# A change to a kernel

A Trainium2 kernel in Tile for eight cores. Each change is traced through the code before it is run; then its result is given, and at the end why.

## The inputs

From the reference program:

~~~python
D_MODEL = 2048
BATCH = 1
SEQ = 256
DEPTH = 1
D_MIX = D_MODEL
CONV_CH = D_MIX // 4
CONV_WIDTH = 31
MLSTM_HEADS = 4
MLSTM_DH = D_MIX // 8
MLSTM_CH = MLSTM_HEADS * MLSTM_DH
QK_CONV_WIDTH = 4
MLSTM_CHUNK = 128
GM_GROUPS = 4
GM_CH = D_MIX // 4
GM_GROUP_CH = GM_CH // GM_GROUPS
GM_CHUNK = 128
D_FF = 4 * D_MODEL
EPS = 1e-6
IN_SIZES = (CONV_CH, CONV_CH,
            MLSTM_CH, MLSTM_CH, MLSTM_CH, MLSTM_CH,
            MLSTM_HEADS, MLSTM_HEADS,
            GM_CH, GM_CH)
N_IN = sum(IN_SIZES)
IN_SPLITS = tuple(int(s) for s in np.cumsum(IN_SIZES)[:-1])
kernel_name = "hybrid_conv_mlstm_gmlp_trunk"
_first_inputs = setup_float32
_narrow_inputs = setup_float32
~~~

The reference program's inputs, by name, type and shape, before any split over the cores:

~~~text
x: bfloat16 [1, 256, 2048]
ln_mix_g: bfloat16 [1, 2048]
w_in: bfloat16 [1, 2048, 6152]
conv_w: bfloat16 [1, 31, 512]
conv_b: bfloat16 [1, 512]
conv_norm_g: bfloat16 [1, 512]
conv_norm_b: bfloat16 [1, 512]
qk_conv_w: bfloat16 [1, 4, 2048]
qk_conv_b: bfloat16 [1, 2048]
igate_b: bfloat16 [1, 4]
fgate_b: bfloat16 [1, 4]
mlstm_norm_g: bfloat16 [1, 1024]
gm_norm_g: bfloat16 [1, 512]
gm_norm_b: bfloat16 [1, 512]
gm_w: bfloat16 [1, 4, 128, 128]
gm_b: bfloat16 [1, 4, 128]
w_out: bfloat16 [1, 2048, 2048]
ln_mlp_g: bfloat16 [1, 2048]
w_up: bfloat16 [1, 2048, 8192]
w_down: bfloat16 [1, 8192, 2048]
final_g: bfloat16 [2048]
~~~

## The kernel

This version passes the check below. Parts that the changes do not touch are left out, as marked.

~~~python
import numpy as np
import ml_dtypes
from concourse import mybir, bass
from concourse.engine_type import EngineType
from concourse.libnrt import ArmIdentity
from concourse.replica_groups import get_dma_mask_from_physical
BF = mybir.dt.bfloat16
F32 = mybir.dt.float32
A = mybir.AluOpType
ACTF = mybir.ActivationFunctionType
A3 = ("core_a", "core_b", "hbm")
A2 = ("core_a", "core_b")
E3 = ("hbm", "core_a", "core_b")
G8 = [list(range(8))]
EPS = 1e-6
def input_shard_spec():
    return {
        "x": (None, None, "hbm"),
        "ln_mix_g": (None, "hbm"),
        "w_in": (None, "hbm", None),
        "conv_w": (None, None, A3),
        "conv_b": (None, A3),
# ... lines 23 to 36 left out
_CORES = {}
def _core(logical):
    if not _CORES:
        for k in range(128):
            a = ArmIdentity(k, n=128)
            _CORES[a.logical] = a.pa
    return _CORES[logical]
def _tables():
    p = np.arange(128)
    ident = np.eye(128, dtype=np.float32)
    triu = (p[:, None] <= p[None, :]).astype(np.float32)
    e64 = (p[:, None] % 64 == np.arange(64)[None, :]).astype(np.float32)
    blk = (p[:, None] % 16 == p[None, :] % 16).astype(np.float32)
    gsel = (p[:, None] == (p[None, :] // 32) + (p[None, :] // 16) % 2 * 4).astype(np.float32)
    taps = np.zeros((128, 32), np.float32)
    for i in range(16):
        if i:
            taps[2 * i - 1, i] = 0.5
        taps[2 * i, 16 + i] = 0.5
    flags = np.zeros((8, 146), np.float32)
    for r in range(8):
        flags[r, r % 2] = 1.0
        for s in range(8):
            if s // 2 == r // 2:
                flags[r, 2 + s] = 1.0
                gm = flags[r, 18:146].reshape(2, 2, 4, 8)
                gm[:, :, r // 2, s] = 1.0
    flags[:, 10:18] = flags[:, 2:10]
    tb = np.concatenate([ident, e64, triu * 0.5, gsel, blk, taps], axis=1).astype(ml_dtypes.bfloat16)
    return tb, flags
def _slot(e):
    return (e % 4) * 2 + e // 4
def kernel(tc, ins, outs):
    nc = tc.nc
    out = outs[0]
    tb_np, fl_np = _tables()
    tb_d = nc.inline_tensor(tb_np, name="tab_bf")
    fl_d = nc.inline_tensor(fl_np, name="tab_flags")
    ET = mybir.EngineType
    with tc.sbuf_pool(name="sb", bufs=1) as sb, tc.psum_pool(name="pp", bufs=8) as pp:
        def S(shape, dt, name):
            return sb.tile(shape, dt, name=name)
        def PS():
            return pp.tile([128, 512], F32, name="ps")
        V, ACT, PE, POOL, SP = nc.vector, nc.scalar, nc.tensor, nc.gpsimd, nc.sync
        ss_r = S([128, 8, 2], F32, "ss_r")
        gz_r = S([128, 8, 16], F32, "gz_r")
        gg_r = S([128, 2, 128], BF, "gg_r")
        cc_r = S([128, 256], BF, "cc_r")
        q_r = S([128, 2, 260], BF, "q_r")
        k_r = S([128, 2, 256], BF, "k_r")
        v_r = S([128, 2, 256], BF, "v_r")
        o_r = S([128, 2, 256], BF, "o_r")
        st_r = S([128, 8, 24], F32, "st_r")
        ac_r = S([128, 8, 256], BF, "ac_r")
        hb_r = S([128, 8, 256], BF, "hb_r")
        xg_r = [S([128, 8, 256], BF, f"xg_r{m}") for m in range(2)]
        xo_r = [S([128, 256], BF, f"xo_r{t}") for t in range(2)]
        cuts = [[(0, 4)], [(0, 1), (1, 2), (2, 3), (3, 3.5), (3.5, 4)]]
        dz_r = [[S([128, int((b - a) * 512)], BF, f"dz_r{t}_{i}") for i, (a, b) in enumerate(cuts[t])] for t in range(2)]
        fo_r = [[S([128, 4, 256], BF, f"fo_r{t}_{h}") for h in range(2)] for t in range(2)]
        shared = [ss_r, gz_r, gg_r, cc_r, q_r, k_r, v_r, o_r, st_r, ac_r, hb_r] + xg_r + xo_r + sum(dz_r + fo_r, [])
        with tc.collective(replica_groups=G8, shared_outs=[t[:] for t in shared], sems=26) as cc, \
                tc.manual_schedule(engines={ET.PE, ET.Activation, ET.DVE, ET.SP, ET.Pool}):
            sem_i = [0]
            def pair(*xs):
                sems = [cc.sems[sem_i[0] + n] for n in range(len(xs))]
                sem_i[0] += len(xs)
                for arm in tc.SwitchCoreId([EngineType.Pool], n=128):
                    me = arm.logical
                    peer = _core(me - me % 8 + ((me % 8) ^ 1))
                    for sem, (dst, src) in zip(sems, xs):
                        cc.remote_dma(dst, src, remote_sem=sem, pid=peer.pnc, routing_id=peer.rid,
                                      dma_engine_mask=get_dma_mask_from_physical(arm.pa.phys, peer.phys))
                for sem, (dst, src) in zip(sems, xs):
                    cc.wait_inc(sem, 16, acquire=[dst])
            def bcast(dst, src, **kw):
                sem = cc.sems[sem_i[0]]
                sem_i[0] += 1
                inc = cc.remote_dma_broadcast_einops(dst, src, remote_sem=sem, **kw)
                cc.wait_inc(sem, inc, acquire=[dst])
            AG = "R p f -> S p R f"
            SYNC = mybir.DependencyInfo(mybir.DependencyClass.Sync, mybir.DependencyReason.DATA)
            flight = []
            def wload(dst, src, after=None, depth=4):
                i = SP.dma_start(out=dst, in_=src)
                if len(flight) >= depth:
                    tc.add_manual_dep(i.ins, flight[-depth].ins.name, SYNC, reason="bounded prefetch")
                if after is not None:
                    tc.add_manual_dep(i.ins, after.ins.name, SYNC, reason="prefetch behind an exchange")
                flight.append(i)
            tb = S([128, 608], BF, "tb")
            lrow = S([8, 128], BF, "lrow")
            xt = S([128, 2, 1024], BF, "xt")
            ACT.dma_start(out=tb[:, 0:128], in_=tb_d[:, 0:128])
            ACT.dma_start(out=lrow[:], in_=ins["ln_mix_g"][0].rearrange("(a p) -> a p", p=128))
            SP.dma_start(out=xt[:, 0, :], in_=ins["x"][0][0:128, :])
            SP.dma_start(out=xt[:, 1, :], in_=ins["x"][0][128:256, :])
            ACT.dma_start(out=tb[:, 128:608], in_=tb_d[:, 128:608])
            ACT.preload_act_table_set("natural_log_exp_and_others")
            ident = tb[:, 0:128]
            e64 = tb[:, 128:192]
            trih = tb[:, 192:320]
            gsel = tb[0:8, 320:448]
            blk_b = tb[:, 448:576]
            taps = tb[0:31, 576:608]
            w_in = ins["w_in"][0]
            wgt = S([128, 8, 8], BF, "wgt")
            wg = S([128, 8, 256], BF, "wg")
            wc = S([128, 8, 256], BF, "wc")
            wq = S([128, 8, 256], BF, "wq")
            wk = S([128, 8, 256], BF, "wk")
            wv = S([128, 8, 256], BF, "wv")
            wo = S([128, 8, 256], BF, "wo")
            pid = nc.sync.partition_id()
            head = (pid >> 1).with_bounds(max_val=3)
            half = pid & 1
            def pieces(dst, off, n):
                src = w_in[:, bass.ds(off, n)].rearrange("(j p) c -> p j c", p=128)
                if n == 256:
                    return [(dst[:, b * 4:b * 4 + 4, :], src[:, b * 4:b * 4 + 4, :]) for b in range(2)]
                return [(dst, src)]
            own = pid * 64
            oth = (head * 128 + (1 - half) * 64).with_bounds(max_val=448)
            fl = S([128, 146], F32, "fl")
            qkr = S([4, 2, 256], BF, "qkr")
            cwr = S([31, 64], BF, "cwr")
            gb = S([128, 2], BF, "gb")
            brow = S([1, 576], BF, "brow")
            gmw = S([128, 128], BF, "gmw")
            prow = S([3, 128], BF, "prow")
            lnp = S([128, 4, 64], BF, "lnp")
            mg = S([128, 256], BF, "mg")
            small = [
                (qkr[:], ins["qk_conv_w"][0].rearrange("t (s f) -> t s f", s=2)[:, :, bass.ds(head * 256, 256)]),
                (cwr[:], ins["conv_w"][0]),
                (gb[:, 0:1], ins["igate_b"][0:1, :].broadcast_to([128, 1])),
                (gb[:, 1:2], ins["fgate_b"][0:1, :].broadcast_to([128, 1])),
                (brow[:, 512:576], ins["conv_b"][0:1, :]),
                (brow[:, 0:512].rearrange("o (s f) -> o s f", s=2),
                 ins["qk_conv_b"].rearrange("o (s f) -> o s f", s=2)[:, :, bass.ds(head * 256, 256)]),
                (gmw[:], ins["gm_w"][0, 0]),
                (prow[0:1, :], ins["gm_b"][0]),
            ] + [(lnp[:, q, :], ins[n][0:1, :].broadcast_to([128, 64]))
                 for q, n in ((2, "gm_norm_g"), (3, "gm_norm_b"), (0, "conv_norm_g"), (1, "conv_norm_b"))] + [
                (mg[:], ins["mlstm_norm_g"][0:1, :].broadcast_to([128, 256])),
                (prow[1:3, :], ins["ln_mlp_g"][0].rearrange("(a p) -> a p", p=128)),
            ]
            big = (pieces(wg[:, :, 128:192], 5128 + oth, 64) + pieces(wg[:, :, 192:256], 5640 + oth, 64)
                   + pieces(wg[:, :, 0:64], 5128 + own, 64) + pieces(wg[:, :, 64:128], 5640 + own, 64)
                   + pieces(wc[:, :, 128:192], oth, 64) + pieces(wc[:, :, 192:256], 512 + oth, 64)
                   + pieces(wc[:, :, 0:64], own, 64) + pieces(wc[:, :, 64:128], 512 + own, 64)
                   + pieces(wk[:], 2048 + head * 256, 256) + pieces(wv[:], 3072 + head * 256, 256)
                   + pieces(wo[:], 4096 + head * 256, 256))
            for p_ in pieces(wq[:], 1024 + head * 256, 256):
                wload(*p_)
            SP.dma_start(out=fl[:], in_=fl_d[bass.ds(pid, 1), :].broadcast_to([128, 146]))
            SP.dma_start(out=wgt[:], in_=w_in[:, 5120:5128].rearrange("(j p) c -> p j c", p=128))
            for n in range(max(len(small), len(big))):
                if n < len(small):
                    SP.dma_start(out=small[n][0], in_=small[n][1])
                if n < len(big):
                    wload(*big[n])
            w_out = ins["w_out"][0]
            wo_ac = S([128, 8, 256], BF, "wo_ac")
            wo_hb = S([128, 8, 256], BF, "wo_hb")
            wload(wo_ac[0:64], w_out[0:512, :].rearrange("(r p) c -> p r c", p=64))
            wload(wo_ac[64:128], w_out[1536:2048, :].rearrange("(r p) c -> p r c", p=64))
            x_own = S([128, 2, 256], BF, "x_own")
            SP.dma_start(out=x_own[:], in_=ins["x"][0][:, bass.ds(head * 256, 256)].rearrange("(t p) c -> p t c", p=128))
            for b in range(2):
                wload(wo_hb[:, b * 4:b * 4 + 4, :], w_out[512 + b * 512:1024 + b * 512, :].rearrange("(j p) c -> p j c", p=128))
            fgr = S([8, 256], BF, "fgr")
            SP.dma_start(out=fgr[:], in_=ins["final_g"].rearrange("(g c) -> g c", g=8))
            wup = [S([128, 8, 1024], BF, f"wup{m}") for m in range(2)]
            wu = ins["w_up"][0].rearrange("(e m p) f -> m p e f", m=2, p=128)
            def load_up(grp, m, after=None):
                for b in range(4):
                    wload(wup[m][:, b * 2:b * 2 + 2, grp * 512:grp * 512 + 512], wu[m][:, b * 2:b * 2 + 2, grp * 512:grp * 512 + 512], after=after)
            load_up(0, 0)
            load_up(0, 1)
            wdn = S([128, 8, 2048], BF, "wdn")
            wd = ins["w_down"][0].rearrange("(j p) c -> p j c", p=128)
            def load_down(n):
                for h in range(2):
                    for b in range(2):
                        wload(wdn[:, b * 4:b * 4 + 4, (n * 2 + h) * 256:(n * 2 + h) * 256 + 256],
                              wd[:, b * 4:b * 4 + 4, h * 1024 + n * 256:h * 1024 + n * 256 + 256])
            ones_w = S([128, 512], BF, "ones_w")
# ... lines 226 to 237 left out
            nhalf = S([128, 4], F32, "nhalf")
            POOL.memset(nhalf[:], -0.5)
            none_c = S([128, 1], F32, "none_c")
            POOL.memset(none_c[:], -1.0)
            sel = S([128, 240], BF, "sel")
            POOL.memset(sel[:], 0.0)
            zero_r = S([128, 256], F32, "zero_r")
            POOL.memset(zero_r[:], 0.0)
            abuf = S([128, 288], BF, "abuf")
            POOL.memset(abuf[:, 0:32], 0.0)
            POOL.memset(abuf[:, 287:288], 0.0)
            q_s = S([128, 2, 260], BF, "q_s")
            rhB = S([128, 260], F32, "rhB")
            kz = S([128, 2, 260], BF, "kz")
            POOL.memset(q_s[:, :, 0:4], 0.0)
            POOL.memset(rhB[:, 0:4], 0.0)
            POOL.memset(kz[:, :, 0:4], 0.0)
            tf = S([128, 384], F32, "tf")
            ident_f, triu_f, blk_f = tf[:, 0:128], tf[:, 128:256], tf[:, 256:384]
            POOL.tensor_copy(out=ident_f, in_=ident)
            POOL.tensor_scalar(out=triu_f, in0=trih, scalar1=2.0, scalar2=None, op0=A.mult)
            POOL.tensor_copy(out=blk_f, in_=blk_b)
            hv = nc.vector.partition_id() & 1
            hq = (hv * 128).with_bounds(max_val=128)
            def warm(n):
                pw_ = PS()
                for _ in range(n):
                    PE.matmul(pw_[:], lhsT=ones_w[:, 0:128], rhs=ones_w[:], start=True, stop=True)
            warm(7)
            ssp = S([128, 2], F32, "ssp")
            junk = S([128, 1024], BF, "junk")
            lng = S([128, 8], F32, "lng")
            xT = S([128, 8, 256], BF, "xT")
            pl = PS()[:].bitcast(BF)
            PE.transpose(pl[:, 0:8], lrow[:], ident[0:8, 0:8])
            V.tensor_copy(out=lng[:], in_=pl[:, 0:8])
            parts = [(0, 0, 4), (0, 4, 8), (1, 0, 4), (1, 4, 6), (1, 6, 8)]
            pts = []
            for t, k0, k1 in parts:
                pt = PS()[:].bitcast(BF).rearrange("p (k f) -> p k f", k=8)
                pts.append(pt)
                for k in range(k0, k1):
                    PE.transpose(pt[:, k, :], xt[:, t, k * 128:k * 128 + 128], ident)
            ACT.activation(out=junk[:], in_=xt[:, 0, :], func=ACTF.Square, accum_out=ssp[:, 0:1])
            ACT.activation(out=junk[:], in_=xt[:, 1, :], func=ACTF.Square, accum_out=ssp[:, 1:2])
            bcast(ss_r[:], ssp[:], repeat=AG)
            for (t, k0, k1), pt in zip(parts[:4], pts):
                V.tensor_tensor(out=xT[:, k0:k1, t * 128:t * 128 + 128], in0=pt[:, k0:k1, :], in1=lng[:, k0:k1].unsqueeze(2).broadcast_to([128, k1 - k0, 128]), op=A.mult)
            for k in range(6, 8):
                ACT.activation(out=xT[:, k, 128:256], in_=pts[4][:, k, :], func=ACTF.Copy, scale=lng[:, k:k + 1])
            warm(3)
            sst = S([128, 2], F32, "sst")
            ssm = S([128, 2, 8], F32, "ssm")
            V.tensor_tensor(out=ssm[:], in0=ss_r[:].rearrange("p r t -> p t r"), in1=fl[:, 2:18].rearrange("p (t r) -> p t r", t=2), op=A.mult)
            V.tensor_reduce(out=sst[:], in_=ssm[:], axis=mybir.AxisListType.X, op=A.add)
            rh = S([128, 2], F32, "rh")
            ACT.activation(out=rh[:], in_=sst[:], func=ACTF.Ln, scale=1.0 / 2048, bias=eps_c[:])
            ACT.activation(out=rh[:], in_=rh[:], func=ACTF.Exp, scale=-0.5)
            mk = S([128, 256], F32, "mk")
            mk_t = S([128, 128], F32, "mk_t")
            mk_f = S([128, 1], F32, "mk_f")
            POOL.tensor_scalar(out=mk_t[:], in0=trih, scalar1=-2e30, scalar2=1e30, op0=A.mult, op1=A.add)
            POOL.tensor_scalar(out=mk_f[:], in0=fl[:, 0:1], scalar1=1e30, scalar2=None, op0=A.mult)
            POOL.tensor_scalar(out=mk[:, 0:128], in0=mk_t[:], scalar1=fl[:, 0:1], scalar2=None, op0=A.mult)
            POOL.tensor_scalar(out=mk[:, 128:256], in0=mk_t[:], scalar1=mk_f[:], scalar2=None, op0=A.max)
            dgr = S([128, 2, 128], F32, "dgr")
            for t in range(2):
                ACT.activation(out=dgr[:, t, :], in_=ident_f, func=ACTF.Copy, scale=rh[:, t:t + 1])
            def chan(w, m, p):
                for k in range(8):
                    PE.matmul(p[:, 0:256], lhsT=w[:, k, m * 128:m * 128 + 128], rhs=xT[:, k, :], start=(k == 0), stop=(k == 7))
            def tok(w, t, p):
                for k in range(8):
                    PE.matmul(p[:, 0:256], lhsT=xT[:, k, t * 128:t * 128 + 128], rhs=w[:, k, :], start=(k == 0), stop=(k == 7))
            def qkconv(z, n, N):
                p = PS()
                for m in range(2):
                    for j in range(4):
                        PE.matmul(p[:, m * N:m * N + N], lhsT=qkd[:, (n * 2 + m) * 4 + j, :], rhs=z[:, m, 1 + j:1 + j + N], start=(j == 0), stop=False)
                    PE.matmul(p[:, m * N:m * N + N], lhsT=brow[0:1, n * 256 + m * 128:n * 256 + m * 128 + 128], rhs=ones_b[0:1, 0:N], start=False, stop=True)
                return p
            pGt = PS()
            for t in range(2):
                for k in range(8):
                    PE.matmul(pGt[:, t * 8:t * 8 + 8], lhsT=xT[:, k, t * 128:t * 128 + 128], rhs=wgt[:, k, :], start=(k == 0), stop=(k == 7))
            gz = S([128, 2, 8], F32, "gz")
            for t in range(2):
                V.tensor_scalar(out=gz[:, t, :], in0=pGt[:, t * 8:t * 8 + 8], scalar1=rh[:, t:t + 1], scalar2=None, op0=A.mult)
            bcast(gz_r[:], gz[:].rearrange("p t c -> p (t c)"), repeat=AG)
            pq_ = [PS(), PS()]
            chan(wq, 0, pq_[0])
            chan(wq, 1, pq_[1])
            pr = PS()
            for t in range(2):
                PE.matmul(pr[:, t * 128:t * 128 + 128], lhsT=ones_f[:], rhs=dgr[:, t, :], start=True, stop=True)
            for m in range(2):
                ACT.copy(out=q_s[:, m, 4:260], in_=pq_[m][:, 0:256])
            ACT.copy(out=rhB[:, 4:260], in_=pr[:, 0:256])
            pp_ = PS()[:].bitcast(BF)
            for s_ in range(2):
                for b in range(2):
                    PE.transpose(pp_[:, (s_ * 2 + b) * 4:(s_ * 2 + b) * 4 + 4], qkr[:, s_, b * 128:b * 128 + 128], ident[0:4, 0:4])
            pw = PS()
            PE.matmul(pw[0:64, 0:16], lhsT=cwr[:], rhs=taps[:, 0:16], start=True, stop=True)
            PE.matmul(pw[64:128, 0:16], lhsT=cwr[:], rhs=taps[:, 16:32], start=True, stop=True)
            pG = [PS(), PS()]
            gg_s = S([128, 2, 128], BF, "gg_s")
            tok(wg, 0, pG[0])
            tok(wg, 1, pG[1])
            gbf = S([128, 2], F32, "gbf")
            V.tensor_copy(out=gbf[:], in_=gb[:])
            pc = S([128, 32], BF, "pc")
            pc32 = S([128, 16], F32, "pc32")
            qkd = S([128, 16, 128], BF, "qkd")
            cvd = S([128, 16, 64], BF, "cvd")
            V.tensor_copy(out=pc[:, 16:32], in_=pw[:, 0:16])
            V.tensor_copy(out=pc32[:], in_=pp_[:, 0:16])
            POOL.tensor_tensor(out=cvd[:], in0=e64.unsqueeze(1).broadcast_to([128, 16, 64]), in1=pc[:, 16:32].unsqueeze(2).broadcast_to([128, 16, 64]), op=A.mult)
            zg = S([128, 16, 8], F32, "zg")
            g2 = S([128, 2, 2], F32, "g2")
            li = S([128, 2], F32, "li")
            xf = S([128, 2], F32, "xf")
            ax = S([128, 2], F32, "ax")
            V.tensor_tensor(out=zg[:], in0=gz_r[:].rearrange("p r c -> p c r"), in1=fl[:, 18:146].rearrange("p (c r) -> p c r", r=8), op=A.mult)
            V.tensor_reduce(out=g2[:].rearrange("p t g -> p (t g)"), in_=zg[:].rearrange("p (a b) r -> p a (b r)", b=4), axis=mybir.AxisListType.X, op=A.add)
            V.tensor_scalar(out=xf[:], in0=g2[:, :, 1], scalar1=gbf[:, 1:2], scalar2=None, op0=A.add)
            V.scalar_tensor_tensor(out=ax[:], in0=xf[:], scalar=-1.0, in1=xf[:], op0=A.mult, op1=A.max)
            ACT.activation(out=ax[:], in_=ax[:], func=ACTF.Exp, scale=-1.0)
            ACT.activation(out=ax[:], in_=ax[:], func=ACTF.Ln, bias=1.0)
            for t in range(2):
                ACT.activation(out=gg_s[:, t, :], in_=pG[t][:, 128:256], func=ACTF.Copy, scale=rh[:, t:t + 1])
            pair((gg_r[:], gg_s[:]), (q_r[:], q_s[:]))
            V.tensor_scalar(out=li[:], in0=g2[:, :, 0], scalar1=gbf[:, 0:1], scalar2=None, op0=A.add)
            def diag(n):
                V.tensor_tensor(out=qkd[:, n * 4:n * 4 + 4, :], in0=ident.unsqueeze(1).broadcast_to([128, 4, 128]),
                                in1=pc32[:, n * 4:n * 4 + 4].unsqueeze(2).broadcast_to([128, 4, 128]), op=A.mult)
            def adiag(n):
                for c in range(n * 4, n * 4 + 4):
                    ACT.activation(out=qkd[:, c, :], in_=ident, func=ACTF.Copy, scale=pc32[:, c:c + 1])
            diag(0)
            diag(1)
            lf = S([128, 2], F32, "lf")
            V.scalar_tensor_tensor(out=lf[:], in0=xf[:], scalar=0.0, in1=ax[:], op0=A.min, op1=A.subtract)
            pC = [PS(), PS()]
            chan(wc, 1, pC[1])
            chan(wc, 0, pC[0])
            c_s = S([128, 256], BF, "c_s")
            ACT.copy(out=c_s[:], in_=pC[1][:, 0:256])
            ACT.preload_act_table_set("exp_and_others")
            pair((cc_r[:], c_s[:]))
            pB = PS()
            PE.matmul(pB[:, 0:1], lhsT=triu_f, rhs=lf[:, 0:1], start=True, stop=True)
            PE.matmul(pB[:, 1:2], lhsT=triu_f, rhs=lf[:, 1:2], start=True, stop=False)
            PE.matmul(pB[:, 1:2], lhsT=ones_f[:], rhs=lf[:, 0:1], start=False, stop=True)
            pk_ = [PS(), PS()]
            k_s = S([128, 2, 256], BF, "k_s")
            chan(wk, 0, pk_[0])
            chan(wk, 1, pk_[1])
            zz = S([128, 2, 128], F32, "zz")
            for t in range(2):
                V.scalar_tensor_tensor(out=zz[:, t, :], in0=pG[t][:, 0:128], scalar=rh[:, t:t + 1], in1=gg_r[:, t, :], op0=A.mult, op1=A.add)
            x2 = S([128, 2, 128], F32, "x2")
            c0 = 0.7978845608028654
            V.tensor_tensor(out=x2[:], in0=zz[:], in1=zz[:], op=A.mult)
            V.tensor_scalar(out=x2[:], in0=x2[:], scalar1=0.044715 * c0, scalar2=c0, op0=A.mult, op1=A.add)
            V.tensor_tensor(out=x2[:], in0=x2[:], in1=zz[:], op=A.mult)
            ACT.copy(out=k_s[:, 0, :], in_=pk_[0][:, 0:256])
            ACT.activation(out=x2[:], in_=x2[:], func=ACTF.Tanh)
            ACT.copy(out=k_s[:, 1, :], in_=pk_[1][:, 0:256])
            pair((k_r[:], k_s[:]))
            zs = S([128, 256], F32, "zs")
            zc = S([128, 256], BF, "zc")
            V.tensor_tensor(out=zs[:], in0=pC[0][:, 0:256], in1=cc_r[:], op=A.add)
            V.tensor_tensor(out=zc[:], in0=zs[:], in1=rhB[:, 4:260], op=A.mult)
            tg = S([64, 256], BF, "tg")
            ACT.activation(out=tg[:], in_=zc[64:128, :], func=ACTF.Tanh, scale=0.5)
            st = S([128, 24], F32, "st")
            ge = S([128, 2, 128], F32, "ge")
            V.scalar_tensor_tensor(out=ge[:], in0=x2[:], scalar=1.0, in1=zz[:], op0=A.add, op1=A.mult)
            for t in range(2):
                V.bn_stats(out=st[:, 12 + t * 6:18 + t * 6], in_=ge[:, t, 64:128])
            V.scalar_tensor_tensor(out=abuf[0:64, 32:288], in0=tg[:], scalar=1.0, in1=zc[0:64, :], op0=A.add, op1=A.mult)
            V.tensor_copy(out=abuf[64:128, 31:287], in_=abuf[0:64, 32:288])
            u = S([128, 2], F32, "u")
            V.tensor_tensor(out=u[:], in0=li[:], in1=pB[:, 0:2], op=A.subtract)
            dgu = S([128, 2, 128], F32, "dgu")
            for t in range(2):
                ACT.activation(out=dgu[:, t, :], in_=ident_f, func=ACTF.Copy, scale=u[:, t:t + 1])
            adiag(2)
            adiag(3)
            qsum = S([128, 2, 132], F32, "qsum")
            qsel = S([128, 2, 132], BF, "qsel")
            V.tensor_tensor(out=qsum[:], in0=q_s[:, :, bass.ds(hq, 132)], in1=q_r[:, :, bass.ds(hq, 132)], op=A.add)
            V.tensor_tensor(out=qsel[:], in0=qsum[:], in1=rhB[:, bass.ds(hq, 132)].unsqueeze(1).broadcast_to([128, 2, 132]), op=A.mult)
            v_s = S([128, 2, 256], BF, "v_s")
            pv_ = [PS(), PS()]
            tok(wv, 0, pv_[0])
            tok(wv, 1, pv_[1])
            for t in range(2):
                ACT.activation(out=v_s[:, t, :], in_=pv_[t][:, 0:256], func=ACTF.Copy, scale=rh[:, t:t + 1])
            pV = PS()
            for t in range(2):
                for n in range(16):
                    PE.matmul(pV[:, t * 64:t * 64 + 64], lhsT=abuf[:, t * 128 + 1 + 2 * n:t * 128 + 1 + 2 * n + 128],
                              rhs=cvd[:, n, :], start=(n == 0), stop=False)
                PE.matmul(pV[:, t * 64:t * 64 + 64], lhsT=ones_b[0:1, 0:128], rhs=brow[0:1, 512:576], start=False, stop=True)
            pq = qkconv(qsel, 0, 128)
            pg = PS()[:].bitcast(BF)
            PE.transpose(pg[:, 0:128], gmw[:], ident)
            PE.transpose(pg[:, 128:129], prow[0:1, :], ident[0:1, 0:1])
            pU = PS()
            for t in range(2):
                PE.matmul(pU[:, t * 128:t * 128 + 128], lhsT=ones_f[:], rhs=dgu[:, t, :], start=True, stop=True)
            qth = S([128, 256], BF, "qth")
            ACT.activation(out=qth[:], in_=pq[:, 0:256], func=ACTF.Tanh, scale=0.5)
            ksum = S([128, 2, 256], F32, "ksum")
            V.tensor_tensor(out=ksum[:], in0=k_s[:], in1=k_r[:], op=A.add)
            V.tensor_tensor(out=kz[:, :, 4:260], in0=ksum[:], in1=rhB[:, 4:260].unsqueeze(1).broadcast_to([128, 2, 256]), op=A.mult)
            pk = qkconv(kz, 1, 256)
            for t in range(2):
                V.bn_stats(out=st[:, t * 6:t * 6 + 6], in_=pV[:, t * 64:t * 64 + 64])
            bcast(st_r[:], st[:], repeat=AG)
            pair((v_r[:], v_s[:]))
            mv = S([128, 4, 2], F32, "mv")
            ve = S([128, 4], F32, "ve")
            rs = S([128, 4], F32, "rs")
            qT = S([128, 2, 128], BF, "qT")
            V.scalar_tensor_tensor(out=qT[:].rearrange("p m n -> p (m n)"), in0=qth[:], scalar=1.0, in1=pq[:, 0:256], op0=A.add, op1=A.mult)
            Mb = S([128, 256], F32, "Mb")
            V.tensor_tensor_scan(out=Mb[:], data0=pU[:, 0:256], data1=zero_r[:], initial=0.0, op0=A.max, op1=A.max)
            kth = S([128, 512], BF, "kth")
            ACT.activation(out=kth[:], in_=pk[:, 0:512], func=ACTF.Tanh, scale=0.5)
            mgh = S([128, 256], BF, "mgh")
            ACT.activation(out=mgh[:], in_=mg[:], func=ACTF.Copy, scale=0.5)
            lnh = S([128, 2, 64], BF, "lnh")
            ACT.activation(out=lnh[:], in_=lnp[:, 0:2, :], func=ACTF.Copy, scale=0.5)
            Parg = S([128, 2, 128], F32, "Parg")
            for t in range(2):
                V.scalar_tensor_tensor(out=Parg[:, t, :], in0=Mb[:, bass.ds(hq, 128)], scalar=u[:, t:t + 1], in1=mk[:, t * 128:t * 128 + 128], op0=A.subtract, op1=A.max)
            Pm = S([128, 2, 128], F32, "Pm")
            ACT.activation(out=Pm[:], in_=Parg[:], func=ACTF.Exp, scale=-1.0)
            ac = S([128, 2, 128], BF, "ac")
            gwT = S([128, 128], BF, "gwT")
# ... lines 481 to 483 left out
            mcol = S([128, 1], F32, "mcol")
            V.scalar_tensor_tensor(out=mk_t[:], in0=Mb[:, bass.ds(hq, 128)], scalar=1.0, in1=ident_f, op0=A.mult, op1=A.mult, accum_out=mcol[:])
            V.tensor_tensor(out=mcol[:], in0=mcol[:], in1=pB[:, bass.ds(hv, 1)], op=A.add)
            V.tensor_scalar(out=mcol[:], in0=mcol[:], scalar1=-40.0, scalar2=None, op0=A.max)
            for n in range(4):
                V.bn_aggr(out=mv[:, n, :], in_=st_r[:, :, n * 6:n * 6 + 6])
            V.tensor_tensor(out=ve[:], in0=mv[:, :, 1], in1=eps4[:], op=A.add)
            POOL.tensor_tensor(out=rs[:], in0=ve[:], in1=nhalf[:], op=A.pow)
            flo = S([128, 1], F32, "flo")
            ACT.activation(out=flo[:], in_=mcol[:], func=ACTF.Exp, scale=-1.0)
            kT = S([128, 2, 256], BF, "kT")
            V.scalar_tensor_tensor(out=kT[:].rearrange("p m n -> p (m n)"), in0=kth[:], scalar=1.0, in1=pk[:, 0:512], op0=A.add, op1=A.mult)
            cn = S([128, 2, 64], F32, "cn")
            tcn = S([128, 2, 64], F32, "tcn")
            gn = S([128, 2, 64], F32, "gn")
            gnb = S([128, 2, 64], BF, "gnb")
            for t in range(2):
                V.tensor_scalar(out=gn[:, t, :], in0=ge[:, t, 64:128], scalar1=mv[:, 2 + t, 0:1], scalar2=rs[:, 2 + t:3 + t], op0=A.subtract, op1=A.mult)
            V.tensor_tensor(out=gn[:], in0=gn[:], in1=lnp[:, 2:3, :].broadcast_to([128, 2, 64]), op=A.mult)
            V.tensor_tensor(out=gnb[:], in0=gn[:], in1=lnp[:, 3:4, :].broadcast_to([128, 2, 64]), op=A.add)
            o_s = S([128, 2, 256], BF, "o_s")
# ... lines 505 to 565 left out
            hbT = S([128, 256], BF, "hbT")
            def ac_half(m):
                for r in range(8):
                    PE.matmul(pX[m][:, 0:256], lhsT=wo_ac[:, r, m * 128:m * 128 + 128], rhs=ac_r[:, r, :], start=False, stop=False)
# ... lines 570 to 593 left out
            warm(4)
            def rowsum(src, name):
                sq = S([128, 1], F32, "sq" + name)
                ACT.activation(out=junk[:, 0:256], in_=src, func=ACTF.Square, accum_out=sq[:])
                return sq
            def rowfac(sq, name, p):
                pqs = PS()
                PE.matmul(pqs[:, 0:1], lhsT=blk_f, rhs=sq[:], start=True, stop=True)
                v = S([128, 1], F32, "v" + name)
                V.tensor_scalar(out=v[:], in0=pqs[:, 0:1], scalar1=1.0 / 2048, scalar2=EPS, op0=A.mult, op1=A.add)
                r = S([128, 1], F32, "r" + name)
                POOL.tensor_tensor(out=r[:], in0=v[:], in1=p, op=A.pow)
                return r
# ... lines 607 to 631 left out
            pz = [None, None]
            def down(t, a, b):
                c0, c1 = int(a * 512), int(b * 512)
                pd = PS()
# ... lines 636 to 642 left out
                for i, (p, q) in enumerate(cuts[t]):
                    if q == b:
                        if t:
                            bcast(dz_r[t][i][:], dzs[t][:, int(p * 512):c1], rearrange="R (S t) c -> S (R t) c")
                        else:
                            bcast(dz_r[t][i][:].rearrange("p (r c) -> p r c", r=8), wq[:], rearrange="R (S t) g c -> S (g t) R c")
            def reduce(t, i):
                if pz[t] is None:
                    pz[t] = PS()
                a, b = cuts[t][i]
                for g in range(int(a * 2), int(b * 2)):
                    o = int(g - a * 2) * 256
                    PE.matmul(pz[t][:, 0:256], lhsT=sel[:, 112 - g * 16:240 - g * 16], rhs=dz_r[t][i][:, o:o + 256], start=(g == 0), stop=(g == 7))
            def resid(t):
                if t:
                    pz[t] = pz[t][:, 0:256]
                else:
                    zsum = S([128, 256], F32, "zsum")
                    V.tensor_reduce(out=zsum[:], in_=dz_r[0][0][:].rearrange("p (r c) -> p c r", r=8), axis=mybir.AxisListType.X, op=A.add)
                    pz[t] = zsum[:]
                x2f = S([128, 256], F32, "x2f")
                V.scalar_tensor_tensor(out=x2f[:], in0=pz[t], scalar=r2[t][:], in1=xo_r[t][:], op0=A.mult, op1=A.add)
                return x2f, rowsum(x2f[:], f"b{t}")
            def finish(t, x2f, sq):
                pqs = PS()
                PE.matmul(pqs[:, 0:1], lhsT=blk_f, rhs=sq[:], start=True, stop=True)
# ... lines 669 to 701 left out
~~~

## The check

Each version is built for the chip and then run in the instruction-level simulator with its race detector on. The run must end, and the outputs must be finite and agree with the reference within bounds. A version can fail by a data race, a semaphore race, a deadlock, NaN or inf, wrong values, a read of memory that it has not written, or a refusal by the build. The simulator fills memory that was never written with NaN and refuses most reads of bytes that still belong to an earlier tile. Tile gives a tile its slot at its first write; tiles of one tag take their slots in the order in which the code first writes them, while other ready work may be reordered; a deadlock over slots is found when the kernel is built.

## Change 1, to the kernel above

~~~diff
--- before.py
+++ after.py
@@ -53,6 +53,14 @@
         if i:
             taps[2 * i - 1, i] = 0.5
         taps[2 * i, 16 + i] = 0.5
+    sel_g = np.zeros((128, 32), np.float32)
+    sel_c = np.zeros((128, 176), np.float32)
+    for q in range(128):
+        ty, c = q // 32, q % 16
+        if ty >= 2:
+            sel_g[q, (ty - 2) * 16 + c] = 1.0
+        else:
+            sel_c[q, 48 + ty * 64 + c] = 1.0
     flags = np.zeros((8, 146), np.float32)
     for r in range(8):
         flags[r, r % 2] = 1.0
@@ -62,7 +70,7 @@
                 gm = flags[r, 18:146].reshape(2, 2, 4, 8)
                 gm[:, :, r // 2, s] = 1.0
     flags[:, 10:18] = flags[:, 2:10]
-    tb = np.concatenate([ident, e64, triu * 0.5, gsel, blk, taps], axis=1).astype(ml_dtypes.bfloat16)
+    tb = np.concatenate([ident, e64, triu * 0.5, gsel, blk, taps, sel_g, sel_c], axis=1).astype(ml_dtypes.bfloat16)
     return tb, flags
 def _slot(e):
     return (e % 4) * 2 + e // 4
@@ -81,8 +89,7 @@
         V, ACT, PE, POOL, SP = nc.vector, nc.scalar, nc.tensor, nc.gpsimd, nc.sync
         ss_r = S([128, 8, 2], F32, "ss_r")
         gz_r = S([128, 8, 16], F32, "gz_r")
-        gg_r = S([128, 2, 128], BF, "gg_r")
-        cc_r = S([128, 256], BF, "cc_r")
+        cx_r = [S([128, 2, 256], BF, f"cx_r{h}") for h in range(2)]
         q_r = S([128, 2, 260], BF, "q_r")
         k_r = S([128, 2, 256], BF, "k_r")
         v_r = S([128, 2, 256], BF, "v_r")
@@ -95,7 +102,7 @@
         cuts = [[(0, 4)], [(0, 1), (1, 2), (2, 3), (3, 3.5), (3.5, 4)]]
         dz_r = [[S([128, int((b - a) * 512)], BF, f"dz_r{t}_{i}") for i, (a, b) in enumerate(cuts[t])] for t in range(2)]
         fo_r = [[S([128, 4, 256], BF, f"fo_r{t}_{h}") for h in range(2)] for t in range(2)]
-        shared = [ss_r, gz_r, gg_r, cc_r, q_r, k_r, v_r, o_r, st_r, ac_r, hb_r] + xg_r + xo_r + sum(dz_r + fo_r, [])
+        shared = [ss_r, gz_r, q_r, k_r, v_r, o_r, st_r, ac_r, hb_r] + cx_r + xg_r + xo_r + sum(dz_r + fo_r, [])
         with tc.collective(replica_groups=G8, shared_outs=[t[:] for t in shared], sems=26) as cc, \
                 tc.manual_schedule(engines={ET.PE, ET.Activation, ET.DVE, ET.SP, ET.Pool}):
             sem_i = [0]
@@ -125,14 +132,14 @@
                 if after is not None:
                     tc.add_manual_dep(i.ins, after.ins.name, SYNC, reason="prefetch behind an exchange")
                 flight.append(i)
-            tb = S([128, 608], BF, "tb")
+            tb = S([128, 816], BF, "tb")
             lrow = S([8, 128], BF, "lrow")
             xt = S([128, 2, 1024], BF, "xt")
             ACT.dma_start(out=tb[:, 0:128], in_=tb_d[:, 0:128])
             ACT.dma_start(out=lrow[:], in_=ins["ln_mix_g"][0].rearrange("(a p) -> a p", p=128))
             SP.dma_start(out=xt[:, 0, :], in_=ins["x"][0][0:128, :])
             SP.dma_start(out=xt[:, 1, :], in_=ins["x"][0][128:256, :])
-            ACT.dma_start(out=tb[:, 128:608], in_=tb_d[:, 128:608])
+            ACT.dma_start(out=tb[:, 128:816], in_=tb_d[:, 128:816])
             ACT.preload_act_table_set("natural_log_exp_and_others")
             ident = tb[:, 0:128]
             e64 = tb[:, 128:192]
@@ -140,10 +147,11 @@
             gsel = tb[0:8, 320:448]
             blk_b = tb[:, 448:576]
             taps = tb[0:31, 576:608]
+            sel_g = tb[:, 608:640]
+            sel_c = tb[:, 640:816]
             w_in = ins["w_in"][0]
             wgt = S([128, 8, 8], BF, "wgt")
-            wg = S([128, 8, 256], BF, "wg")
-            wc = S([128, 8, 256], BF, "wc")
+            wx = S([128, 8, 512], BF, "wx")
             wq = S([128, 8, 256], BF, "wq")
             wk = S([128, 8, 256], BF, "wk")
             wv = S([128, 8, 256], BF, "wv")
@@ -156,8 +164,6 @@
                 if n == 256:
                     return [(dst[:, b * 4:b * 4 + 4, :], src[:, b * 4:b * 4 + 4, :]) for b in range(2)]
                 return [(dst, src)]
-            own = pid * 64
-            oth = (head * 128 + (1 - half) * 64).with_bounds(max_val=448)
             fl = S([128, 146], F32, "fl")
             qkr = S([4, 2, 256], BF, "qkr")
             cwr = S([31, 64], BF, "cwr")
@@ -182,21 +188,21 @@
                 (mg[:], ins["mlstm_norm_g"][0:1, :].broadcast_to([128, 256])),
                 (prow[1:3, :], ins["ln_mlp_g"][0].rearrange("(a p) -> a p", p=128)),
             ]
-            big = (pieces(wg[:, :, 128:192], 5128 + oth, 64) + pieces(wg[:, :, 192:256], 5640 + oth, 64)
-                   + pieces(wg[:, :, 0:64], 5128 + own, 64) + pieces(wg[:, :, 64:128], 5640 + own, 64)
-                   + pieces(wc[:, :, 128:192], oth, 64) + pieces(wc[:, :, 192:256], 512 + oth, 64)
-                   + pieces(wc[:, :, 0:64], own, 64) + pieces(wc[:, :, 64:128], 512 + own, 64)
-                   + pieces(wk[:], 2048 + head * 256, 256) + pieces(wv[:], 3072 + head * 256, 256)
+            big = (pieces(wk[:], 2048 + head * 256, 256) + pieces(wv[:], 3072 + head * 256, 256)
                    + pieces(wo[:], 4096 + head * 256, 256))
+            wxs = w_in[:, bass.ds(((pid >> 1) * 512 + (pid >> 2) * 4104).with_bounds(max_val=5640), 512)].rearrange("(j p) c -> p j c", p=128)
+            for b in range(4):
+                wload(wx[:, b * 2:b * 2 + 2, :], wxs[:, b * 2:b * 2 + 2, :])
+            SP.dma_start(out=fl[:], in_=fl_d[bass.ds(pid, 1), :].broadcast_to([128, 146]))
             for p_ in pieces(wq[:], 1024 + head * 256, 256):
                 wload(*p_)
-            SP.dma_start(out=fl[:], in_=fl_d[bass.ds(pid, 1), :].broadcast_to([128, 146]))
             SP.dma_start(out=wgt[:], in_=w_in[:, 5120:5128].rearrange("(j p) c -> p j c", p=128))
-            for n in range(max(len(small), len(big))):
-                if n < len(small):
-                    SP.dma_start(out=small[n][0], in_=small[n][1])
-                if n < len(big):
-                    wload(*big[n])
+            for n, p_ in enumerate(big):
+                for d_, s_ in small[n * 2:n * 2 + 2]:
+                    SP.dma_start(out=d_, in_=s_)
+                wload(*p_)
+            for d_, s_ in small[len(big) * 2:]:
+                SP.dma_start(out=d_, in_=s_)
             w_out = ins["w_out"][0]
             wo_ac = S([128, 8, 256], BF, "wo_ac")
             wo_hb = S([128, 8, 256], BF, "wo_hb")
@@ -316,6 +322,23 @@
                         PE.matmul(p[:, m * N:m * N + N], lhsT=qkd[:, (n * 2 + m) * 4 + j, :], rhs=z[:, m, 1 + j:1 + j + N], start=(j == 0), stop=False)
                     PE.matmul(p[:, m * N:m * N + N], lhsT=brow[0:1, n * 256 + m * 128:n * 256 + m * 128 + 128], rhs=ones_b[0:1, 0:N], start=False, stop=True)
                 return p
+            px = [PS() for _ in range(4)]
+            xs = S([128, 4, 256], BF, "xs")
+            wxv = wx[:].rearrange("p k (s b c) -> p k b s c", b=4, c=16)
+            def conv_in(t, b, k):
+                PE.matmul(px[b][:, t * 128:t * 128 + 128], lhsT=wxv[:, k, b], rhs=xT[:, k, t * 128:t * 128 + 128], start=(k == 0), stop=(k == 7))
+            for k2 in range(4):
+                for b in range(4):
+                    for k in range(k2 * 2, k2 * 2 + 2):
+                        conv_in(0, b, k)
+            for b in range(4):
+                for k in range(8):
+                    conv_in(1, b, k)
+                if b % 2:
+                    ACT.copy(out=xs[:, b, :], in_=px[b][:, 0:256])
+                    bcast(cx_r[b // 2][:].rearrange("p b n -> p (b n)"), xs[:, b - 1:b + 1, :].rearrange("p b n -> p (b n)"), rearrange="R (S t) n -> S (R t) n")
+                else:
+                    V.tensor_copy(out=xs[:, b, :], in_=px[b][:, 0:256])
             pGt = PS()
             for t in range(2):
                 for k in range(8):
@@ -340,10 +363,6 @@
             pw = PS()
             PE.matmul(pw[0:64, 0:16], lhsT=cwr[:], rhs=taps[:, 0:16], start=True, stop=True)
             PE.matmul(pw[64:128, 0:16], lhsT=cwr[:], rhs=taps[:, 16:32], start=True, stop=True)
-            pG = [PS(), PS()]
-            gg_s = S([128, 2, 128], BF, "gg_s")
-            tok(wg, 0, pG[0])
-            tok(wg, 1, pG[1])
             gbf = S([128, 2], F32, "gbf")
             V.tensor_copy(out=gbf[:], in_=gb[:])
             pc = S([128, 32], BF, "pc")
@@ -352,7 +371,6 @@
             cvd = S([128, 16, 64], BF, "cvd")
             V.tensor_copy(out=pc[:, 16:32], in_=pw[:, 0:16])
             V.tensor_copy(out=pc32[:], in_=pp_[:, 0:16])
-            POOL.tensor_tensor(out=cvd[:], in0=e64.unsqueeze(1).broadcast_to([128, 16, 64]), in1=pc[:, 16:32].unsqueeze(2).broadcast_to([128, 16, 64]), op=A.mult)
             zg = S([128, 16, 8], F32, "zg")
             g2 = S([128, 2, 2], F32, "g2")
             li = S([128, 2], F32, "li")
@@ -364,9 +382,8 @@
             V.scalar_tensor_tensor(out=ax[:], in0=xf[:], scalar=-1.0, in1=xf[:], op0=A.mult, op1=A.max)
             ACT.activation(out=ax[:], in_=ax[:], func=ACTF.Exp, scale=-1.0)
             ACT.activation(out=ax[:], in_=ax[:], func=ACTF.Ln, bias=1.0)
-            for t in range(2):
-                ACT.activation(out=gg_s[:, t, :], in_=pG[t][:, 128:256], func=ACTF.Copy, scale=rh[:, t:t + 1])
-            pair((gg_r[:], gg_s[:]), (q_r[:], q_s[:]))
+            pair((q_r[:], q_s[:]))
+            POOL.tensor_tensor(out=cvd[:], in0=e64.unsqueeze(1).broadcast_to([128, 16, 64]), in1=pc[:, 16:32].unsqueeze(2).broadcast_to([128, 16, 64]), op=A.mult)
             V.tensor_scalar(out=li[:], in0=g2[:, :, 0], scalar1=gbf[:, 0:1], scalar2=None, op0=A.add)
             def diag(n):
                 V.tensor_tensor(out=qkd[:, n * 4:n * 4 + 4, :], in0=ident.unsqueeze(1).broadcast_to([128, 4, 128]),
@@ -378,13 +395,15 @@
             diag(1)
             lf = S([128, 2], F32, "lf")
             V.scalar_tensor_tensor(out=lf[:], in0=xf[:], scalar=0.0, in1=ax[:], op0=A.min, op1=A.subtract)
-            pC = [PS(), PS()]
-            chan(wc, 1, pC[1])
-            chan(wc, 0, pC[0])
-            c_s = S([128, 256], BF, "c_s")
-            ACT.copy(out=c_s[:], in_=pC[1][:, 0:256])
             ACT.preload_act_table_set("exp_and_others")
-            pair((cc_r[:], c_s[:]))
+            pG = PS()
+            for t in range(2):
+                for b in range(4):
+                    PE.matmul(pG[:, t * 128:t * 128 + 128].rearrange("p (y b c) -> p b y c", y=2, b=4)[:, b],
+                              lhsT=cx_r[b // 2][:, b % 2, t * 128:t * 128 + 128], rhs=sel_g, start=True, stop=True)
+            pC = PS()
+            for b in range(4):
+                PE.matmul(pC[:, 0:256], lhsT=sel_c[:, 48 - b * 16:176 - b * 16], rhs=cx_r[b // 2][:, b % 2, :], start=(b == 0), stop=(b == 3))
             pB = PS()
             PE.matmul(pB[:, 0:1], lhsT=triu_f, rhs=lf[:, 0:1], start=True, stop=True)
             PE.matmul(pB[:, 1:2], lhsT=triu_f, rhs=lf[:, 1:2], start=True, stop=False)
@@ -395,7 +414,7 @@
             chan(wk, 1, pk_[1])
             zz = S([128, 2, 128], F32, "zz")
             for t in range(2):
-                V.scalar_tensor_tensor(out=zz[:, t, :], in0=pG[t][:, 0:128], scalar=rh[:, t:t + 1], in1=gg_r[:, t, :], op0=A.mult, op1=A.add)
+                V.tensor_scalar(out=zz[:, t, :], in0=pG[:, t * 128:t * 128 + 128], scalar1=rh[:, t:t + 1], scalar2=None, op0=A.mult)
             x2 = S([128, 2, 128], F32, "x2")
             c0 = 0.7978845608028654
             V.tensor_tensor(out=x2[:], in0=zz[:], in1=zz[:], op=A.mult)
@@ -405,10 +424,8 @@
             ACT.activation(out=x2[:], in_=x2[:], func=ACTF.Tanh)
             ACT.copy(out=k_s[:, 1, :], in_=pk_[1][:, 0:256])
             pair((k_r[:], k_s[:]))
-            zs = S([128, 256], F32, "zs")
             zc = S([128, 256], BF, "zc")
-            V.tensor_tensor(out=zs[:], in0=pC[0][:, 0:256], in1=cc_r[:], op=A.add)
-            V.tensor_tensor(out=zc[:], in0=zs[:], in1=rhB[:, 4:260], op=A.mult)
+            V.tensor_tensor(out=zc[:], in0=pC[:, 0:256], in1=rhB[:, 4:260], op=A.mult)
             tg = S([64, 256], BF, "tg")
             ACT.activation(out=tg[:], in_=zc[64:128, :], func=ACTF.Tanh, scale=0.5)
             st = S([128, 24], F32, "st")
~~~

### Trace

1. Hunks in order.
 - `_tables`: adds `sel_g` (128x32) and `sel_c` (128x176); the concatenation grows.
 - Receive tiles: `gg_r`, `cc_r` give way to `cx_r[0..1]`, [128,2,256] bf16, also in `shared`.
 - `tb`: 608 to 816 columns, with the second ACT load and two new views.
 - Weights: `wg`, `wc` give way to `wx` [128,8,512]; `own`, `oth` go.
 - SP order: `wx` in four pieces, `fl`, `wq`, `wgt`, then `small` interleaved with six `big` pieces.
 - New block: four PSUM tiles `px`, `xs`, `conv_in`, two `bcast` calls.
 - Old `pG` pair, `gg_s`, `tok(wg,..)` removed; `cvd` moves behind `pair((q_r[:], q_s[:]))`.
 - `pC` pair, `c_s`, `pair((cc_r..))` removed; `pG` and `pC` become selector matmuls.
 - `zz` and `zc` lose their adds; `zs` goes.

2. Tables. 128+64+128+128+128+32 = 608, plus 32 is 640, plus 176 is 816. The views 608:640 and 640:816 agree, and `tb[:, 128:816]` is loaded whole before use. The largest `sel_c` column written is 48+64+15 = 127, inside 176. Zeros and ones are exact in bf16.

3. Does `wxs` address the right columns? The offset is `(pid >> 1) * 512 + (pid >> 2) * 4104`. pid 0,1: 0. pid 2,3: 512. pid 4,5: 1024+4104 = 5128. pid 6,7: 1536+4104 = 5640. IN_SIZES puts the conv parts at 0 and 512, and the gm parts at 5120+8 = 5128 and 5640. 5640+512 = 6152 = N_IN, so the bound 5640 is exact. Four pieces of two k-blocks each fill all eight of `wx`.

4. The load loop. `big` holds 2+2+2 = 6 pieces, `small` 8+4+2 = 14. Trip 0 issues small 0,1 and trip 5 issues 10,11; the tail `small[12:]` issues the last two. Nothing is lost. The manual dependence points at an earlier SP load only (`flight[-depth]`), so no cycle forms. `fl` still has its load ahead of `ssm`.

5. `conv_in` shapes. `wxv` regroups column s*64+b*16+c to [k, b, s, c]; `wxv[:, k, b]` is 128 x (8,16), with partitions still from dim 0. Output partition is s*16+c and holds channel s*64+b*16+c. N is 128 per matmul, fp32, in one bank. A two-dimensional free pattern for the stationary operand is an element step along the partition, which the encoding described in the Trainium skill's SBUF page allows.

6. Do the accumulation groups in one bank destroy each other? The PSUM page says a `first_mm` clears bits over the whole bank x quadrants, so an open group beside it would be lost. For `px[0]`, t=0: k2=0 gives k=0,1; k2=1 gives 2,3; k2=3 gives 6,7 with stop. Interleaving runs over b, which are different banks. The t=1 start in `px[0]` comes after t=0 has seen k=7, and only bits are cleared, so the data stays. The groups are sequential in each bank.

7. The exchange. For b=1 the source is `xs[:, 0:2, :]`, for b=3 `xs[:, 2:4, :]`; V writes b=0,2 and ACT writes b=1,3, each before its `bcast` in code, so Tile has the producers to wait for. V never rewrites `xs`. With `"R (S t) n -> S (R t) n"`, S=8 and t=16: core S receives row R*16+c from sender R, which is that sender's partition S*16+c, channel S*64+b*16+c. All 128 rows x 512 columns of each `cx_r` are written by the eight senders. `cx_r` has its own buffers, is written once and read after `acquire=[dst]`.

8. Semaphores. Removed: two in the gg/q pair and one in the cc pair, three. Added: two broadcasts and one q pair, three. The index stays within the same total against `sems=26`, and each transfer still owns a separate entry, so no two transfers feed one wait.

9. Selector arithmetic. Row q = R*16+c has ty = q//32 = R//2, and the two halves R=2ty, 2ty+1 both carry a 1, so the two K halves are summed. For `pC`, `sel_c[:, 48-16b:176-16b]` column m matches when m = ty*64+16b+c: b=0 slices 48:176, b=3 slices 0:128. Value lands on partitions 0..63 and gate on 64..127, as `zc[64:128]` and `zc[0:64]` expect. For `pG`, output columns are y*64+16b+c with y = ty-2: 5128 first, 5640 second, as the old `wg` 0:64 and 64:128. Token is the partition, since `lhsT` is `cx_r[..][:, b%2, t*128..]`.

10. `pG` uses `start=True` eight times in one bank. Could an earlier block be lost? Each block is a single matmul with nothing to add later, and clearing affects bits only; the eight blocks cover 2 x 2 x 4 x 16 = 256 columns, all read by `zz`. Output [128,2,16] against rhs 32 columns: 32 elements each side.

11. Scaling. Old `zz` was partial*rh plus a peer part already times rh; now (sum)*rh. `zc` is the sum times `rhB`. Equal, apart from one more bf16 rounding of the core's own half. `V.tensor_scalar` and `V.tensor_tensor` each take one PSUM input, the permitted number.

12. PSUM slots. Before `px` come one warm, `pl`, five `pts`, one warm: eight. `px0..3` take slots freed by warm, `pl` and `pts`, whose V readers are queued before any V copy of `px`. `pts[4]` is read by ACT before `rh`. `pGt`, `pq_`, `pr`, `pp_`, `pw`, `pG`, `pC` follow, and the `px` copies on V and ACT stand before the readers of all of these. From `pB` to `pU` the order is unchanged (`pk_` x2, `pv_` x2, `pV`, `pq`, `pg`, `pU`), with two tiles fewer ahead. `pB` remains live until `mcol`, but `pk_`, `pv_`, `pG`, `pC` are drained by V and ACT instructions that do not need `pU`.

13. Cross-engine waits. Pool: ss, masks, cx0, cx1, gz, q, then `cvd`. cx0 needs `xs` 0,1, hence PE, hence `xT` and `wx`; none of these wait on a later Pool instruction. `dgr` ahead of ACT's copy needs `rh`, from the earlier ss broadcast. `cvd` now waits behind the q pair, which needs only `q_s`; its reader `pV` comes much later on PE. PE waits on cx before `pB`; `lf` for `pB` comes from gz, not from PE work behind it. No cycle.

14. Space: removed 8192+2048+1024 = 11264 B per partition, added 8192+2048+2048+416 = 12704. Growth is 1440 B; the total cannot be formed with tiles left out. Later uses of the removed names lie in unprinted lines, if anywhere; none shows in the printed ones.

15. The riskiest access is the PE read of `cx_r` in the selector matmuls; `cc.wait_inc(sem, inc, acquire=[dst])` closes it, and the index algebra of steps 7 and 9 lands each channel correctly. Remaining doubt is builder acceptance of the multi-dimensional matmul operands and the space total. The forecast is that the version passes.

Verdict before the run: it passes the check (chance of passing: 83 in 100).

### Result

The version was refused by the build.

~~~text
AssertionError: matmul: the stationary operand (lhsT) lowers to [[4096, 128], [64, 8], [1, 16]], which must be a [K, M] pattern with exactly one free dimension (got 3 dims including the partition dim); slice or rearrange lhsT so its free dims merge (the compiler back end: "RHS AP can only have one free dimension")
~~~

## Trying a fix

The message concerns `lhsT` of `conv_in`: `wxv[:, k, b]`. `wx` has rows of 8*512 = 4096 elements, and the grouping `(s b c)` leaves s at step 64 and c as 16 elements at step 1, hence `[64, 8], [1, 16]`. These do not merge, since 64 is not 16. The `wxv` line set it off. A repair needs 128 columns at one step, with each core's 16 channels still on partitions S*16 to S*16+15. Channel 4*m+b on partition m = S*16+c does both: it equals S*64+4*c+b. The selectors must then restore the local channel 4*c+b, so `sel_c`, its windows and the `pG` columns change together. The `pG` output is also two free dimensions; 4*(y*16+c)+b makes it one. Permuting in the `wx` load instead would break its long runs.

~~~diff
--- before.py
+++ after.py
@@ -61,5 +61,5 @@
             sel_g[q, (ty - 2) * 16 + c] = 1.0
         else:
-            sel_c[q, 48 + ty * 64 + c] = 1.0
+            sel_c[q, 48 + ty * 64 + c * 4] = 1.0
     flags = np.zeros((8, 146), np.float32)
     for r in range(8):
@@ -325,5 +325,5 @@
             px = [PS() for _ in range(4)]
             xs = S([128, 4, 256], BF, "xs")
-            wxv = wx[:].rearrange("p k (s b c) -> p k b s c", b=4, c=16)
+            wxv = wx[:].rearrange("p k (m b) -> p k b m", b=4)
             def conv_in(t, b, k):
                 PE.matmul(px[b][:, t * 128:t * 128 + 128], lhsT=wxv[:, k, b], rhs=xT[:, k, t * 128:t * 128 + 128], start=(k == 0), stop=(k == 7))
@@ -400,9 +400,9 @@
             for t in range(2):
                 for b in range(4):
-                    PE.matmul(pG[:, t * 128:t * 128 + 128].rearrange("p (y b c) -> p b y c", y=2, b=4)[:, b],
+                    PE.matmul(pG[:, t * 128:t * 128 + 128].rearrange("p (n b) -> p b n", b=4)[:, b],
                               lhsT=cx_r[b // 2][:, b % 2, t * 128:t * 128 + 128], rhs=sel_g, start=True, stop=True)
             pC = PS()
             for b in range(4):
-                PE.matmul(pC[:, 0:256], lhsT=sel_c[:, 48 - b * 16:176 - b * 16], rhs=cx_r[b // 2][:, b % 2, :], start=(b == 0), stop=(b == 3))
+                PE.matmul(pC[:, 0:256], lhsT=sel_c[:, 48 - b:176 - b], rhs=cx_r[b // 2][:, b % 2, :], start=(b == 0), stop=(b == 3))
             pB = PS()
             PE.matmul(pB[:, 0:1], lhsT=triu_f, rhs=lf[:, 0:1], start=True, stop=True)
~~~

`lhsT` becomes [[4096, 128], [4, 128]], one free dimension. The last one in `sel_c` is at 48+64+60 = 172, inside its 176 columns and inside the last window 45:173, so each window maps c to ty*64+4*c+b. The `pG` output becomes 32 columns at step 4, the shape of `sel_g`. No tile, semaphore or byte is added. What remains is a fault that the refusal hid: the space total, slots, or a removed name in left-out lines. These weigh modestly. Chance of passing: 85 in 100.

The patched version was refused by the build.

~~~text
ValueError: Not enough space for pool "sb" with 208.65625 kb per partition, max_allocated=0 in MemoryType.SB. There was 207.8740234375 kb per partition left
Pool allocated at kernel.py:84
~~~

### A second try, on top of the first

The first fault is gone: the build passes the stationary operand and now shows the space fault it hid. Pool `sb` asks for 208.65625 KiB per partition and 207.8740234375 are left, 801 B too few. Change 1 set this off: `cx_r`, `wx`, `xs` and the wider `tb` take 12704 B where the removed tiles took 11264, so 1440 B more; the first try added none. A repair must free 801 B without touching the exchange. `dgr` and `dgu` are both [128, 2, 128] float32, 1024 B each. In printed lines `dgr` is last read by the `pr` matmuls. `dgu` needs `u`, which needs `pB`, written by PE after `pr`. One tile therefore serves both. Reusing a source of a broadcast, such as `xs`, would instead bring in waits for remote transfers.

~~~diff
--- before.py
+++ after.py
@@ -438,5 +438,5 @@
             u = S([128, 2], F32, "u")
             V.tensor_tensor(out=u[:], in0=li[:], in1=pB[:, 0:2], op=A.subtract)
-            dgu = S([128, 2, 128], F32, "dgu")
+            dgu = dgr
             for t in range(2):
                 ACT.activation(out=dgu[:, t, :], in_=ident_f, func=ACTF.Copy, scale=u[:, t:t + 1])
~~~

The pool falls by 1 KiB to 207.65625, which leaves 223 B. ACT's second writes to the tile wait for PE's reads into `pr`, and those already precede `pB` and `u`, so no cycle arises. The risks are a left-out line that still reads `dgr` as the diagonal of `rh`, which is unlikely, and a later fault in PSUM slots or in the exchange that neither build reached. The second weighs more. Chance of passing: 84 in 100.

The patched version passed the check.

The run confirms both repairs in the simulator; the patched version was not run on a chip. It cures the refusals and gives up no printed part of the change. The shared `dgr` puts ACT's second writes behind PE's reads into `pr`, an order that `pB` and `u` already force. That no left-out line reads `dgr` later was a guess, which the pass supports. Columns 0 to 44 of `sel_c` are unused and could also go.

## Why change 1 failed

The rule comes from the build's refusal: all free dimensions of a plain matmul's stationary operand (no `perf_mode=DoubleRow`) must merge into one. Before the change, each printed `lhsT` was a plain column slice or a whole tile, so there was nothing to merge.

The second rule is the space rule: with `bufs=1`, each differently named tile of `sb` takes its own bytes, whether or not its life overlaps another's. Sharing one tile between two uses that follow each other removes one of them from the total.

On a chip. The build refuses this version, so no program exists and nothing reaches a chip.

The trace in hindsight. Step 5 went wrong. It accepted `wxv[:, k, b]` as "128 x (8,16)" because "A two-dimensional free pattern for the stationary operand is an element step along the partition, which the encoding described in the Trainium skill's SBUF page allows". That page describes compute operands in general; the build's message shows a narrower rule for the matmul's `lhsT`, which this view breaks.

The printed code gave a hint: other `lhsT` operands, such as `w[:, k, m * 128:m * 128 + 128]` or `abuf[:, t * 128 + 1 + 2 * n:t * 128 + 1 + 2 * n + 128]`, have one free dimension. Step 15 named "builder acceptance of the multi-dimensional matmul operands" as a doubt without working out the steps.

Step 14 counted the growth of 1440 B rightly and left the total open. The second refusal shows that this growth did not fit, so the change had two faults, and the first hid the other. The doubt about space deserved more weight.

Steps 3 and 8 hold. Steps 7 and 9 hold on paper for the contiguous layout, but no run shows it; the patched version deals the channels out at step 4. Step 12's "two tiles fewer ahead" counts `pG` and `pC` alone; with the four `px` tiles, two more PSUM tiles than before are written ahead of `pB`. That miscount has no part in either refusal.

To carry over. When a change hands a matmul a rearranged view as `lhsT`, write out its [step, count] list and check that all free dimensions merge into one; a strided single dimension passed here, a split one did not. When a change also enlarges a nearly full pool, name tiles that can be shared before trusting that the growth fits.
